# A change to a kernel

A Trainium2 kernel in raw Bass. Each change is traced through the code before it is run; then its result is given, and at the end why.

## The inputs

From the reference program:

~~~python
D_MODEL = 1024
BATCH = 1
SEQ = 512
DEPTH = 2
HEAD_DIM = 64
N_TOK_HEADS = 12
N_KV_HEADS = 3
GQA_GROUP = N_TOK_HEADS // N_KV_HEADS
N_MEM_HEADS = 4
N_MEM = 256
Q_W = N_TOK_HEADS * HEAD_DIM
KV_W = N_KV_HEADS * HEAD_DIM
QM_W = N_MEM_HEADS * HEAD_DIM
IN_W = Q_W + 2 * KV_W + QM_W
MIX_WIDTH = Q_W + QM_W
D_FF = -(-8 * D_MODEL // (3 * 256)) * 256
N_MIXERS = 3
BLOCK = 128
A_RADIUS = 128
C_GROUPS = ((128, 1), (512, 4), (2048, 16))
ROPE_THETA = 500000.0
ROPE_DIMS = HEAD_DIM // 4
AXIAL_THETA = 10000.0
GRID_W = 64
EPS = 1e-6
N_A = (DEPTH + 2) // N_MIXERS
N_B = (DEPTH + 1) // N_MIXERS
ATTN_SCALE = HEAD_DIM ** -0.5
DEPTH_2 = 1
RW_HEADS = 8
RW_HEAD_DIM = 64
RW_DIM = RW_HEADS * RW_HEAD_DIM
W_LORA = 64
A_LORA = 64
G_LORA = 128
GN_EPS = 64e-5
MLA_HEADS = 8
QK_NOPE = 64
QK_ROPE = 32
V_HEAD = 64
Q_LORA = 384
KV_LORA = 256
ROPE_THETA_2 = 10000.0
Q_BLOCK = 128
N_GROUPS = 4
EXPERTS_PER_GROUP = 8
N_EXPERTS = N_GROUPS * EXPERTS_PER_GROUP
TOP_K = 2
D_EXPERT = 256
def setup_inputs(seed=0):
    out = dict(first_inputs(seed))
    for name, value in second_inputs(seed + 1).items():
        if name != "x":
            out[name + "_2"] = value
    return out
def setup_inputs(seed=0):
    import zlib
    import numpy as np
    out = dict(_drawn_inputs(seed))
    spreads = {}
    factors = {'mem_norm_g': 2.865,
     'attn_sink': 8.0,
     'qk_norm_g': 7.762,
     'g_ffn_post': 2.87,
     'mix_norm_g_2': 5.446,
     'rw_w_up_2': 27.824,
     'rw_a0_2': 5.454,
     'rw_k_k_2': 24.824,
     'rw_k_a_2': 3.383,
     'rw_gn_w_2': 46.59,
     'rw_gn_b_2': 55.077,
     'mla_g_qa_2': 8.0,
     'mla_g_kva_2': 7.623,
     'ffn_norm_g_2': 14.521,
     'moe_b_group_2': 38.606,
     'moe_b_router_2': 44.701,
     'final_norm_g_2': 7.788}
    for name, (base, spread) in spreads.items():
        noise = np.random.default_rng([zlib.crc32(name.encode()), seed]).standard_normal(out[name].shape)
        drawn = base * np.exp(spread * noise) if base else spread * noise
        out[name] = __import__('jax').numpy.asarray(drawn.astype(out[name].dtype))
    for name, factor in factors.items():
        out[name] = (out[name] * factor).astype(out[name].dtype)
    return out
~~~

## The kernel

This version passes the check below. Parts that the changes do not touch are left out, as marked.

~~~python
from contextlib import ExitStack, nullcontext
import numpy as np
import concourse.bass as bass
from concourse import mybir
F32 = mybir.dt.float32
I32 = mybir.dt.int32
F32R = mybir.dt.float32r
U32 = mybir.dt.uint32
ALU = mybir.AluOpType
ACT = mybir.ActivationFunctionType
AX = mybir.AxisListType.X
P = 128
NT = 4
S = 512
D = 1024
NB = 24
# ... lines 17 to 21 left out
CONST = {}
def const_table():
    parts, at = [], [0]
# ... lines 25 to 49 left out
    up = lambda n: (sc // (2 * n) == tc // (2 * n)) & (sc % (2 * n) < n) & (tc % (2 * n) >= n)
# ... lines 51 to 85 left out
    last = None
class Mark:
    counting = True
    def __init__(self, sem, by, step=1):
        self.sem, self.by, self.step, self.n, self.at = sem, by, step, 0, {}
    def up(self, *name):
        self.n += self.step
        self.at[name] = self.n
        self.by.last = (self.sem, self.n)
        return self.sem, self.step
    def __getitem__(self, name):
        name = name if isinstance(name, tuple) else (name,)
        return self.sem, (self.at.get(name, self.step) if Mark.counting else self.at[name])
def build(nc, I, out, hn_scr, y_scr, x_scr, consts):
    with ExitStack() as ctx:
        marks = []
        def mark(name, by, step=1):
            marks.append(Mark(ctx.enter_context(nc.semaphore(name)), by, step))
            return marks[-1]
        pe, vec, act, pool, queue = [Order() for _ in range(5)]
        AR_N = 53200
        arena_at = -(-nc.sbuf_base // 32) * 32
        arena = ctx.enter_context(nc.sbuf_tensor("arena", [P, AR_N], F32))
        ps = [ctx.enter_context(nc.psum_tensor(f"ps{i}", [P, 512], F32))[:, :] for i in range(8)]
        def place(name, col, n, dt=F32):
            assert 0 <= col and col + n <= AR_N, (name, col, n)
            if dt == F32:
                return arena[:, col:col + n]
            return nc.alloc_sbuf_tensor_at(name, [P, n], dt, offset=arena_at + 4 * col)[:, :]
# ... lines 115 to 120 left out
        X = i4(Xf)
# ... lines 122 to 125 left out
        C = place("C", top, NCONST)
        k_ = lambda n: C[:, CONST[n][0]:CONST[n][1]]
        ident = k_("ident")
# ... lines 129 to 138 left out
        def small(n):
            stp[0] += n
            assert stp[0] <= 900
            return st[:, stp[0] - n:stp[0]]
        U0 = -(-(st0 + 900) // 8) * 8
# ... lines 144 to 157 left out
        def at(name, col, n):
            assert col + n <= 27648, name
            return place(name, U0 + col, n)
# ... lines 161 to 169 left out
        def bank(e, key, by, step, of=allb):
            b = of.ids[of.n % len(of.ids)]
            of.n += 1
            if freed[b] is not None:
                e.wait_ge(*freed[b][0][freed[b][1]])
            freed[b] = (by, step)
            key = key if isinstance(key, tuple) else (key,)
            assert key not in seat or not Mark.counting, key
            seat[key] = b
            return ps[b]
        held = lambda *key: ps[seat.get(key, 0) if Mark.counting else seat[key]]
        def mm(e, o, l, r, start, stop):
            return e.matmul(o, l, r, start=start, stop=stop, skip_group_check=True)
# ... lines 183 to 278 left out
        def a_norm_tile(e, tag, i):
            src, nt, D_, scr, g, dst = NORMS[tag]
            e.activation(scr(i), src(i), ACT.Square, scale=float(D_ ** -0.5), accum_out=NS[tag][0][:, i:i + 1]).then_inc(
# ... lines 282 to 325 left out
        def a_split(e, hi, view, *name):
            e.wait_ge(*v_half[name])
            e.activation(view(hi[1]), view(hi[0]), ACT.Copy).then_inc(*a_half.up(*name))
# ... lines 329 to 356 left out
        def a_mkv_bank(e, l, i):
            e.wait_ge(*p_mkv["mkv", l, i])
            bk = held("mkv", l, i)
            e.activation(KM[:, i, :], bk[:, 0:256], ACT.Copy).then_inc(*a_mkv.up("km", l, i))
            e.activation(VM[:, i, :], bk[:, 256:512], ACT.Copy).then_inc(*a_mkv.up("vm", l, i))
# ... lines 362 to 380 left out
        def a_mkv_turn(e, l, i, hp):
            e.wait_ge(*p_mkv["kms", l, i, hp])
            e.activation(KMS[:, :, 2 * hp:2 * hp + 2, i * P:(i + 1) * P], held("kms", l, i, hp).rearrange(
                "p (v h q) -> p v h q", v=2, h=2), ACT.Copy).then_inc(*a_mkv.up("kms", l, i, hp))
# ... lines 385 to 547 left out
        def a_qkv_bank(e, l, i, c):
            c0, n = CHUNKS[c]
            e.wait_ge(*p_qkv["qkv", l, i, c])
            e.activation(QKV[:, i, c0:c0 + n], held("qkv", l, i, c)[:, 0:n], ACT.Copy).then_inc(*a_qkv.up("out", l, i, c))
# ... lines 552 to 576 left out
        def v_head_norm(e, i):
# ... lines 578 to 586 left out
            e.tensor_scalar(ms, ms, 1 / 64.0, eps6, ALU.mult, ALU.add).then_inc(*v_qkv.up("mean", i))
# ... lines 588 to 603 left out
        def a_head_root(e, i):
            ms = TM[:, 0:15]
            e.wait_ge(*v_qkv["mean", i])
# ... lines 607 to 701 left out
        def a_divisors(e, u, last):
# ... lines 703 to 705 left out
            e.activation(RDEN, held("r", u["name"])[:, 0:256], ACT.Copy).then_inc(*a_att.up("r", u["name"]))
        def turned(u, k):
            return p_att[("turned", u["name"]) if k == u["n"] // P - 1 else ("t", u["name"], k)]
        def a_turns(e, u, old):
            if old:
                e.wait_ge(*p_att["pv", old])
            for k in range(u["n"] // P):
                if not on_vec(k):
                    e.wait_ge(*turned(u, k))
                    e.activation(u["pt"][:, k, :], held("t", u["name"], k), ACT.Copy).then_inc(*a_att.up("pt", u["name"], k))
# ... lines 716 to 781 left out
        def a_prepare(e, l, g, i):
# ... lines 783 to 786 left out
            e.activation(QST[:, gb, :, i * P:(i + 1) * P], held("q", l, g, i).rearrange("p (h q) -> p h q", h=4),
                         ACT.Copy).then_inc(*a_att.up("q", l, g, i))
            if g < 3:
                e.wait_ge(*p_att["k", l, g, i])
                e.activation(KST[:, gb, :, i * P:(i + 1) * P], held("k", l, g, i)[:, 0:256].rearrange(
                    "p (v q) -> p v q", v=2), ACT.Copy).then_inc(*a_att.up("k", l, g, i))
# ... lines 793 to 897 left out
        def v_post_step(e, tag, i, mean_beside=lambda: None, square_beside=lambda: None):
# ... lines 899 to 907 left out
            if i < NT:
                e.wait_ge(*g_pow[(*tag, i)])
                e.scalar_tensor_tensor(X[:, i], z["o"](i), RS[:, c], X[:, i], ALU.mult, ALU.add).then_inc(
# ... lines 911 to 915 left out
            if i < NT:
# ... lines 917 to 922 left out
                e.tensor_scalar(z["scr"](i), X[:, i], RS2[:, c], None, ALU.mult).then_inc(*v_post.up(*tag, "normed", i))
# ... lines 924 to 936 left out
        def a_post_step(e, tag, i):
            z = POST[tag]
            if i < NT:
                e.wait_ge(*v_post[(*tag, "sum", i)])
                e.wait_ge(*act.last)
                e.activation(z["junk"](i), X[:, i], ACT.Square, scale=1 / 32.0, accum_out=MS2[:, i:i + 1]).then_inc(
                    *a_post.up(*tag, "x", i))
            if i and z["split"]:
                hi = z["split"][0]
                for x in ((), (), (), range(NT))[i - 1] if tag == ("dn", 1) else (i - 1,):
                    e.wait_ge(*v_half[(*tag, x)])
                    e.activation(tile_of(x)(hi[1]), tile_of(x)(hi[0]), ACT.Copy).then_inc(*a_half.up(*tag, x))
# ... lines 949 to 1016 left out
        def a_o_high(e, l, i):
            e.wait_ge(*v_half["O", l, i])
            e.activation(tile_of(i)(T16r), tile_of(i)(T16f), ACT.Copy).then_inc(*a_half.up("O", l, i))
        def a_wo(e, l):
# ... lines 1021 to 1024 left out
            for k in range(4):
                e.wait_ge(*v_half["W", l, k])
                e.activation(WOH[l][k][1], WOH[l][k][0], ACT.Copy).then_inc(*a_half.up("W", l, k))
# ... lines 1028 to 1045 left out
        DN_K = [(0, 8), (8, 16), (16, 22)]
# ... lines 1047 to 1102 left out
        def p_down(e, l):
            tag = ("dn", l)
            def part(n, i, ks):
                q, h = n // 2, n % 2
                wv, ts = halves(DNJ(l, n)), slice(i * P, (i + 1) * P)
                for k in ks:
                    k_ = k - DN_K[q][0]
# ... lines 1110 to 1267 left out
        def a_columns(e):
            first = a_rows(e, 0)
            seen = 0
            for s4, (c0, nc_) in enumerate(ZC):
                for q in range(nc_):
# ... lines 1273 to 1281 left out
                    e.activation(ZI[:, c % 2, 1:513], held("z", c), ACT.Copy).then_inc(*a_z.up("zi", c))
# ... lines 1283 to 1340 left out
        def p_rows(e, j):
# ... lines 1342 to 1360 left out
            mm(e, bk, k_("bones"), T1, True, True).then_inc(*p_rw.up("bon", j))
            yield from (12, 13)
        def a_rows(e, j):
# ... lines 1364 to 1371 left out
            e.activation(T5, k0_, ACT.Copy, scale=gcol("rw_k_k_2")[:, js]).then_inc(*a_rw.up("kk1", j))
# ... lines 1373 to 1379 left out
            e.activation(T3, T1, ACT.Exp, scale=-1.0).then_inc(*a_rw.up("down", j))
# ... lines 1381 to 1387 left out
            e.wait_ge(*v_rw["at", j])
# ... lines 1389 to 1391 left out
        def v_rows(e, j):
# ... lines 1393 to 1399 left out
            e.tensor_tensor_scan(T1, k_("keep"), T0, 0.0, ALU.mult, ALU.add).then_inc(*v_rw.up("scan", j))
# ... lines 1401 to 1418 left out
            e.scalar_tensor_tensor(ARt[:, :, 0:128], v4(T0), -1.0, v4(T5), ALU.mult, ALU.mult).then_inc(*v_rw.up("at", j))
# ... lines 1420 to 1439 left out
        def p_group_norm(e, j):
            e.wait_ge(*v_rw["y", j, 1])
            bk = bank(e, ("mean", j), v_rw, ("yc", j), sideb)
            mm(e, bk, k_("bmean"), y_, True, True).then_inc(*p_rw.up("mean", j))
# ... lines 1444 to 1465 left out
        def v_group_norm(e, j):
            BON = SETS[j % 2][3]
            yield 1
            e.wait_ge(*p_rw["mean", j])
            e.tensor_tensor(yc, y_, held("mean", j), ALU.subtract).then_inc(*v_rw.up("yc", j))
# ... lines 1471 to 1527 left out
        def a_front(e, j):
# ... lines 1529 to 1531 left out
            for x, dst in enumerate((VT[j % 2], Kt, Bt)):
                e.wait_ge(*p_rw["T", j, x])
                e.activation(dst, v4(held("T", j, x)), ACT.Copy).then_inc(*a_rw.up("T", j, x))
# ... lines 1535 to 1537 left out
            e.activation(AU.rearrange("p (h m) n -> p m h n", h=2)[:, :, :, 0:64], halves_of(held("T", j, 3)), ACT.Copy).then_inc(
# ... lines 1539 to 1541 left out
            e.activation(AU[:, :, 64:128], i8(held("us", j)), ACT.Copy).then_inc(*a_rw.up("us", j))
            yield
        def v_front(e, j):
# ... lines 1545 to 1547 left out
            for mp in range(2):
                e.wait_ge(*p_rw["gm", j, mp])
                for hh in range(2):
                    e.tensor_tensor(GM[:, 4 * hh + 2 * mp:4 * hh + 2 * mp + 2, :],
                                    held("gm", j, mp, hh).rearrange("p (i n) -> p i n", i=2),
                                    k_("mgram").unsqueeze(1).broadcast_to((P, 2, 256)), ALU.mult).then_inc(
# ... lines 1554 to 1558 left out
            for hh in range(2):
                e.tensor_tensor(XX[:, 4 * hh:4 * hh + 4, 0:64], held("low", j, hh)[:, 0:256].rearrange("p (m n) -> p m n", m=4),
                                k_("low1").unsqueeze(1).broadcast_to((P, 4, 64)), ALU.mult).then_inc(*v_rw.up("low", j, hh))
            e.wait_ge(*v_rw["gm", j, 1, 1])
            e.tensor_tensor(XX[:, :, 64:128], GM[:, :, 0:64], k_("up1").unsqueeze(1).broadcast_to((P, 8, 64)), ALU.mult).then_inc(
# ... lines 1564 to 1566 left out
            e.tensor_tensor(XX.rearrange("p i (x n) -> p i x n", x=2), XX.rearrange("p i (x n) -> p i x n", x=2),
                            k_("ident64").unsqueeze(1).unsqueeze(1).broadcast_to((P, 8, 2, 64)), ALU.add).then_inc(
# ... lines 1569 to 1648 left out
        def a_middle(e, j):
            for lv in range(5):
                for q in range(2):
                    e.wait_ge(*p_rw["t1", j, lv, q])
                    e.activation(T1b[:, 4 * q:4 * q + 4, :], held("t1", j, lv, q)[:, 0:256].rearrange("p (i n) -> p i n", i=4),
                                 ACT.Copy).then_inc(*a_rw.up("t1", j, lv, q))
# ... lines 1655 to 1657 left out
            for q in range(2):
                e.wait_ge(*p_rw["pp", j, q])
                e.activation(PP[:, 4 * q:4 * q + 4, :], v4(held("pp", j, q)), ACT.Copy).then_inc(*a_rw.up("pp", j, q))
# ... lines 1661 to 1782 left out
        p_la, v_la, a_la = mark("la_bank", pe), mark("la_step", vec), mark("la_moved", act)
        KF = at("KF", 3200, 3072).rearrange("p (i h d) -> p i h d", i=4, h=8)
        YMT = k3(at("YMT", 6272, 2048))
        QS = at("QS", 8832, 3072).rearrange("p (i h d) -> p i h d", i=4, h=8)
        QTh, KTh = [at(n, c, 2048).rearrange("p (h t) -> p h t", h=4) for n, c in (("QTh", 11904), ("KTh", 13952))]
        VV = at("VV", 22016, 2048).rearrange("p (i h d) -> p i h d", i=4, h=8)
        TMP = at("TMP", 26112, 512)
        GX = both("GX", 0, 4096)
        YR = Z[:, 0:4, :]
        posf = small(4)
# ... lines 1793 to 1795 left out
        def v_angles(e):
# ... lines 1797 to 1806 left out
            e.tensor_tensor(a3(ang), posf.unsqueeze(2).broadcast_to((P, 4, 16)), k_("invf").unsqueeze(1).broadcast_to((P, 4, 16)),
# ... lines 1808 to 1810 left out
            e.tensor_scalar(nn, ang, float(1 / (2 * np.pi)), None, ALU.mult).then_inc(*mk)
# ... lines 1812 to 1819 left out
            c2 = float(np.float32(np.round((2 * np.pi - c1) * 2 ** 20) / 2 ** 20))
            c3 = float(2 * np.pi - c1 - c2)
# ... lines 1822 to 1836 left out
            e.tensor_scalar(nn, nn, -1.0, float(np.pi / 2), ALU.mult, ALU.add).then_inc(*mk)
# ... lines 1838 to 1890 left out
        def a_latent(e, other):
# ... lines 1892 to 1894 left out
            for name, dst, n in (("cq", CQ, 384), ("ck", CK, 288)):
                for i in range(NT):
                    if i % 2 == 0:
                        e.wait_ge(*p_la[name, i])
                        e.activation(dst[:, i, :], held(name, i)[:, 0:n], ACT.Copy).then_inc(*a_la.up(name, i))
# ... lines 1900 to 1907 left out
            for i in range(NT):
                e.wait_ge(*p_la["qu", i, 0])
                e.activation(QS[:, i, 0:4, :], held("qu", i, 0)[:, 0:384].rearrange("p (h d) -> p h d", h=4),
                             ACT.Copy).then_inc(*a_la.up("qu", i, 0))
            for i in range(NT):
                for h in range(2):
                    e.wait_ge(*p_la["kv", i, h])
                    b4 = held("kv", i, h).rearrange("p (h d) -> p h d", h=4)
                    e.activation(KF[:, i, 4 * h:4 * h + 4, 0:64], b4[:, :, 0:64], ACT.Copy).then_inc(*a_la.up("k", i, h))
                    e.activation(VV[:, i, 4 * h:4 * h + 4, :], b4[:, :, 64:128], ACT.Copy).then_inc(*a_la.up("v", i, h))
            for q in range(4):
                a_split(e, GX, chunk(1024 * q), "gx", q)
            for g in range(2):
                for s, dst in ((0, QTh), (1, KTh)):
                    for h in (0, 2):
                        e.wait_ge(*p_la["hT", g, s, h])
                        e.activation(dst[0:96, h, :], held("hT", g, s, h)[0:96, :], ACT.Copy).then_inc(
# ... lines 1925 to 1968 left out
        p_ga, v_ga, a_ga = mark("branch_bank", pe), mark("branch_step", vec), mark("branch_tanh", act)
        SG = at("SG", 12928, 2048).rearrange("p (b t) -> p b t", b=4)
        MH, ML = both("MH", U0 + 2048, 4096), both("ML", U0 + 8832, 4096)
        MT = k3(ML[0])
        HN = [at("HN0", 25600, 1024), PB2, at("HN2", 24576, 1024), at("HN3", 12928, 1024)]
        ms_n, rs_n = small(4), small(4)
        YLO = (both("YRL", U0, 2048), both("YML", U0 + 6272, 2048))
        YHI = [[both(f"YH{br}{k}", c, 512) for k, c in enumerate(cs)] for br, cs in enumerate((
            (U0 + 26624, U0 + 27136, U0 + 27648, U0 + 8320), (U0 + 26112, U0 + 24576, U0 + 25088, U0 + 25600)))]
# ... lines 1978 to 2075 left out
        p_ou, v_ou, a_ou = mark("out_bank", pe), mark("out_step", vec), mark("out_squared", act)
# ... lines 2077 to 2112 left out
        def v_out_stage(e):
# ... lines 2114 to 2116 left out
            for h in range(2):
                if h == 0:
                    v_take(e, OUTJ(1), 4096)
                for i in range(NT):
                    xs = X[:, i, 512 * h:512 * h + 512]
                    e.wait_ge(*p_ou["ou", h, i])
                    e.tensor_tensor(xs, xs, held("ou", h, i), ALU.add).then_inc(*v_ou.up("x", h, i))
                    if h:
# ... lines 2125 to 2128 left out
                        e.tensor_scalar(ms_n[:, c], ms_n[:, c], eps6, None, ALU.add).then_inc(*v_ou.up("mean", i))
                        e.wait_ge(*g_pow["hn", i])
                        e.tensor_scalar(HN[i], X[:, i], rs_n[:, c], None, ALU.mult).then_inc(*v_ou.up("hn", i))
# ... lines 2132 to 2136 left out
        def a_out_stage(e):
            a_take(e, OUTJ(1), 4096)
            for i in range(NT):
                e.wait_ge(*v_ou["x", 1, i])
                e.activation(HN[i], X[:, i], ACT.Square, scale=1 / 32.0, accum_out=ms_n[:, i:i + 1]).then_inc(*a_ou.up("sq", i))
# ... lines 2142 to 2147 left out
        p_ro, v_ro, a_ro = mark("router_bank", pe), mark("router_step", vec), mark("router_exp", act)
        RB = [at("RB0", 13952, 1408), at("RB1", 10368, 2560)]
# ... lines 2150 to 2159 left out
        TQ, POS = rbuf(1, 256, 2, 4), rbuf(1, 128, 4)
        CNT, XN, XEND, XSTA = [rbuf(1, 32) for _ in range(4)]
        OHP, OHB = at("OHP", 12928, 1024).rearrange("p (q i n) -> p q i n", q=2, i=4), rbuf(1, 192, 2, 4)
        C7, X7, XB = rbuf(1, 224), rbuf(1, 56).rearrange("p (j n) -> p j n", n=7), rbuf(1, 512)
        PS2, SQ2, G2, ISX, XB2, HX, HM, CM, CX, PRT, SLT = [rbuf(1, 8) for _ in range(11)]
        assert rp[0] <= 1408 and rp[1] <= 2560
        q4 = lambda ap: ap.rearrange("p (q i) -> p q i", q=2)
        ng, sg, gg, e2, w1, w2, dn = [small(4) for _ in range(7)]
# ... lines 2168 to 2173 stand in the diff
            e.wait_ge(*v_ou["h", i, 1])
            for k in range(8):
                t = mm(e, bk[:, 0:36], HT[:, k, i * P:(i + 1) * P], rw[:, k, :], k == 0, k == 7)
            t.then_inc(*p_ro.up("lg", i))
        def v_choose(e, i):
            def go(*name):
                e.wait_ge(*vec.last)
                return v_ro.up(*name)
            i4_, i32_ = k_("iota")[:, 0:4], k_("iota")[:, 0:32]
# ... lines 2183 to 2196 left out
            e.tensor_scalar(OG[:, i, :], i4_, F8[:, i, 0:1], None, ALU.is_equal).then_inc(*m)
            m = go()
            e.tensor_scalar(OM[:, i, :], OG[:, i, :], 1.0, -NEG, ALU.subtract, ALU.mult).then_inc(*m)
            e.tensor_tensor(g8(FMk[:, i, :]), g8(LG[:, i, :]), OG[:, i, :].unsqueeze(2).broadcast_to((P, 4, 8)),
                            ALU.mult).then_inc(*v_ro.up("own", i))
# ... lines 2202 to 2211 left out
            for q in range(2):
                e.tensor_scalar(OH[:, q, i, :], i32_, K2[:, 4 * q + i:4 * q + i + 1], None, ALU.is_equal).then_inc(
# ... lines 2214 to 2216 left out
        def p_router(e):
# ... lines 2218 to 2220 left out
            e.matmul(bk[:, 0:P], k_("triu"), MM_, start=True, stop=False, skip_group_check=True)
            for n in range(1, NT + 1):
                t = e.matmul(bk[:, 32 * n:160], k_("ones"), MM_[:, 0:NT + 1 - n, :], start=False, stop=n == NT,
# ... lines 2224 to 2235 left out
        def v_numbers(e, part, c0, n, read):
# ... lines 2237 to 2241 left out
            e.scalar_tensor_tensor(YPL[:, cs], k_("iota")[:, cs], 128.0, YPL[:, cs], ALU.mult, ALU.add).then_inc(
                *v_ro.up("y_block", c0))
            e.wait_ge(*vec.last)
            e.tensor_scalar(YIX[:, cs].bitcast(U32), YPL[:, cs], k_("tokid")[:, 0:1], 1024.0, ALU.add, ALU.add).then_inc(
# ... lines 2246 to 2253 left out
        def v_router(e):
# ... lines 2255 to 2265 left out
            def one_hot(part, q, c0, n, block):
                m = go("block", part, q)
                e.tensor_tensor(OHB[:, q, :, c0:c0 + n], k_("iota")[:, c0:c0 + n].unsqueeze(1).broadcast_to((P, NT, n)),
                                of(block, q, n), ALU.is_equal).then_inc(*m)
                m = go("ohb", part, q)
                e.tensor_tensor(OHB[:, q, :, c0:c0 + n], OHB[:, q, :, c0:c0 + n],
                                k_("tokid").unsqueeze(2).broadcast_to((P, NT, n)), ALU.mult).then_inc(*m)
            def one_hot_place(part, q, place_):
                e.tensor_tensor(OHP[:, q], k_("iota").unsqueeze(1).broadcast_to((P, NT, P)), of(place_, q, P),
                                ALU.is_equal).then_inc(*v_ro.up("ohp", part, q))
# ... lines 2276 to 2295 left out
            seven = k_("iota")[:, 1:8]
# ... lines 2297 to 2302 left out
            e.tensor_tensor_scan(XEND, k_("ones")[:, 0:32], XN, 0.0, ALU.mult, ALU.add).then_inc(*m)
# ... lines 2304 to 2313 left out
            e.tensor_tensor(PRT, PS2, G2, ALU.subtract).then_inc(*v_ro.up("within"))
# ... lines 2315 to 2319 left out
            e.scalar_tensor_tensor(CX, HX, -8.0, XB2, ALU.mult, ALU.add).then_inc(*m)
            e.tensor_tensor(HX, HX, HM, ALU.subtract).then_inc(*v_ro.up("hd"))
            m = go()
            e.scalar_tensor_tensor(CX, CX, 16.0, CM, ALU.add, ALU.subtract).then_inc(*m)
            e.tensor_tensor(HX, HX, ISX, ALU.mult).then_inc(*v_ro.up("hi"))
            m = go()
            e.tensor_tensor(CX, CX, ISX, ALU.mult).then_inc(*m)
            e.tensor_tensor(PRT, PRT, HX, ALU.add).then_inc(*v_ro.up("p1"))
            m = go()
            e.tensor_tensor(CX, CX, CM, ALU.add).then_inc(*m)
            e.tensor_tensor(PRT, PRT, HM, ALU.add).then_inc(*v_ro.up("p2"))
            m = go("place")
            e.tensor_scalar(PRT, PRT, 64.0, None, ALU.mult).then_inc(*m)
            for q in range(2):
                one_hot("more", q, 16, 8, CX)
            e.wait_ge(*p_ro["idx"])
            for q in range(2):
                one_hot_place("more", q, PRT)
        def v_router_end(e):
            def go(*name):
# ... lines 2340 to 2354 stand in the diff
            e.reciprocal(gg, sg).then_inc(*v_ro.up("gg"))
            e.wait_ge(*a_ro["e2"])
            e.tensor_scalar(w1, e2, 1.0, None, ALU.add).then_inc(*v_ro.up("w1"))
            m = go()
            e.reciprocal(w1, w1).then_inc(*m)
            m = go()
# ... lines 2361 to 2374 stand in the diff
        XG = [at("XG0", 25600, 1024), PB2]
        YB = [place("YB0", top + P + 2048, 1024), at("YB1", 24576, 1024)]
        XTm = [place(f"XTm{q}", top + P + 1024 * q, 1024).rearrange("p (k t) -> p k t", k=8) for q in range(2)]
# ... lines 2378 to 2383 stand in the diff
        def expert_weights(e, w, n, x):
            if n < 16:
                return w[expert_of(n, x)].rearrange("(p k) n -> p k n", p=P)
            j = n - 16 + 8 * x
            r = e.value_load(ebi[0:1, j:j + 1].bitcast(I32), min_val=0, max_val=31)
            return w[bass.ds(r, 1), :, :].rearrange("o (p k) n -> p (o k) n", p=P)
        def s_gate_up(e, u):
            if u >= RING:
                e.wait_ge(*p_mo["up", (u - RING) // 2])
            if u // 2 == LAST:
                s_gate_up_half(e, u, 0, d_gu[u % RING].up(u))
                return
            e.dma_start(WGU[u % RING].rearrange("p (k n) -> p k n", k=8), expert_weights(e, Wgu, u // 2, u % 2)).then_inc(
                *d_gu[u % RING].up(u))
        def s_gate_up_half(e, u, h, raised):
            ks = slice(4 * h, 4 * h + 4)
            e.dma_start(WGU[u % RING].rearrange("p (k n) -> p k n", k=8)[:, ks],
                        expert_weights(e, Wgu, u // 2, u % 2)[:, ks]).then_inc(*raised)
        def s_down(e, u):
            if u >= RING:
                e.wait_ge(*p_mo["down", (u - RING) // 2])
            e.dma_start(WDN[u % RING].rearrange("p (k n) -> p k n", k=2), expert_weights(e, Wdn, u // 2, u % 2)).then_inc(
                *d_dn[u % RING].up(u))
        def s_first_experts(e):
# ... lines 2408 to 2411 left out
            s_down(e, 0)
            s_down(e, 1)
# ... lines 2414 to 2417 left out
            s_down(e, 2)
            for u in (3, 4):
                s_gate_up(e, u)
                s_down(e, u)
# ... lines 2422 to 2425 left out
            e.wait_ge(*p_ro["more"])
            s_down(e, 5)
        def s_experts(e, n):
            for m in [n + 1] if n not in (15, NB - 1) else []:
                for u in (2 * m, 2 * m + 1):
                    if u >= RING:
                        s_gate_up(e, u)
# ... lines 2433 to 2440 stand in the diff
                for u in (32, 33):
                    s_gate_up(e, u)
            s_experts(e, n)
        def g_rows(e, n):
            if n >= 2:
                e.wait_ge(*p_mo["xT", n - 2, 1])
            if n == 16:
# ... lines 2448 to 2450 left out
        def p_expert_x(e, n):
            xg = XG[n % 2]
            for hf in range(2):
                bk = bank(e, ("xT", n, hf), v_mo, ("xT", n, hf))
# ... lines 2455 to 2457 left out
                t.then_inc(*p_mo.up("xT", n, hf))
        def v_expert_x(e, n):
            for hf in range(2):
                e.wait_ge(*p_mo["xT", n, hf])
                e.tensor_tensor(XTm[n % 2][:, 4 * hf:4 * hf + 4, :], k4(held("xT", n, hf)),
                                fg[:, 4 * hf:4 * hf + 4].unsqueeze(2).broadcast_to((P, 4, P)), ALU.mult).then_inc(
                    *v_mo.up("xT", n, hf))
# ... lines 2465 to 2473 stand in the diff
                e.wait_ge(*d_gu[u % RING][u])
            e.wait_ge(*v_mo["xT", n, 1])
            for k in range(8):
                for x in range(2):
                    if n == LAST and k == 4:
                        e.wait_ge(*d_half[x]["in"])
                    t = mm(e, bk[HALF[x], :], XTm[n % 2][:, k, HALF[x]], w[x][:, k, :], k == 0, k == 7)
            t.then_inc(*p_mo.up("up", n))
        def a_expert_up(e, n):
            e.wait_ge(*p_mo["up", n])
# ... lines 2484 to 2489 stand in the diff
            e.scalar_tensor_tensor(th, th, 1.0, bk[:, 0:256], ALU.add, ALU.mult).then_inc(*v_mo.up("silu", n))
            e.wait_ge(*vec.last)
            e.scalar_tensor_tensor(a, th, 0.5, bk[:, 256:512], ALU.mult, ALU.mult).then_inc(*v_mo.up("a", n))
        def p_expert_down(e, n):
            a, aT = ACTB[n % 2], AT_[n % 2]
            bk = bank(e, ("aT", n), a_mo, ("aT", n))
            e.wait_ge(*v_mo["a", n])
            for k in range(2):
                t = tr(e, bk[:, k * P:(k + 1) * P], a.rearrange("p (q k) -> p k q", k=2)[:, k, :])
            t.then_inc(*p_mo.up("aT", n))
            w = [WDN[(2 * n + x) % RING].rearrange("p (k n) -> p k n", k=2) for x in range(2)]
# ... lines 2501 to 2507 stand in the diff
                        t = mm(e, bk[HALF[x], :], aT[:, k, HALF[x]], w[x][:, k, 512 * h:512 * h + 512], k == 0, k == 1)
                t.then_inc(*p_mo.up(*(("down", n) if h else ("y", n))))
        def a_expert_down(e, n):
# ... lines 2511 to 2529 stand in the diff
            for n in range(n0, n1):
                expert and expert(e, n)
            for n in range(n0, min(n0 + 4, n1)):
                rows and rows(e, n)
            x and x(e, n0)
# ... lines 2535 to 2547 stand in the diff
                m.at["first",] = m.n
            e.wait_ge(*v_ro["eb"])
            e.wait_ge(*d_fill["all"])
            count = e.value_load(ebi[0:1, NX:NX + 1].bitcast(I32), min_val=0, max_val=NX)
            with e.If(count < 1):
                for m in ends:
                    e.wait_ge(m.sem, m.n)
                for m in own:
                    e.wait_ge(*m["first"])
                    e.sem_inc(m.sem, m.at.get(("last",), 0) - m.at["first",])
            with e.If(count > 0):
                blocks(e, 16, NB, **parts)
                for m in ends:
# ... lines 2561 to 2590 stand in the diff
                e.wait_ge(*a_fin["sq", i])
                e.tensor_scalar(ms_f[:, c], ms_f[:, c], eps6, None, ALU.add).then_inc(*v_fin.up("mean", i))
            def last(i):
# ... lines 2594 to 2615 stand in the diff
            last(2)
# ... lines 2617 to 2623 stand in the diff
            for i in range(NT):
                g_root(e, ms_f[:, i:i + 1], rs_f[:, i:i + 1], v_fin["mean", i], "final", i)
        def sync(e):
            for i in range(NT):
                e.dma_start(X[:, i], I["x"][0, i * P:(i + 1) * P, :]).then_inc(*d_x[i].up("all"))
            e.dma_start(C[:, 0:P], consts[:, 0:P]).then_inc(*d_first.up("ident"))
            rows, r0 = [], 0
            for name, l, n in GROWS:
# ... lines 2632 to 2660 left out
            for j in range(WOJ(0, 0), len(jobs)):
# ... lines 2662 to 2671 left out
                if j == ZJ[0] + 1:
                    e.wait_ge(*v_post["dn", 1, "sum", 3])
                    e.dma_start(x_scr.rearrange("(i p) d -> p i d", p=P), X).then_inc(*d_xio.up("out"))
            e.wait_ge(*p_ga["ga", 3, 1, 1])
            e.wait_ge(*d_xio["out"])
            e.dma_start(X, x_scr.rearrange("(i p) d -> p i d", p=P)).then_inc(*d_xio.up("in"))
# ... lines 2678 to 2680 left out
            for i in range(NT):
                e.wait_ge(*v_fin["out", i])
                e.dma_start(out_v[:, i, :], X[:, i, :]).then_inc(*d_out[i].up("all"))
            for i in range(NT):
                e.wait_ge(*d_out[i]["all"])
        def tensor(e):
# ... lines 2687 to 2703 left out
            experts(e, (p_mo,), x=p_expert_x, up=p_expert_up, down=p_expert_down)
            p_final(e)
        def vector(e):
# ... lines 2707 to 2724 left out
            experts(e, (v_mo,), x=v_expert_x, up=v_expert_up, down=v_expert_down)
            v_final(e)
        def scalar(e):
# ... lines 2728 to 2748 left out
            experts(e, (a_mo,), up=a_expert_up, down=a_expert_down)
            a_final(e)
        def gpsimd(e):
# ... lines 2752 to 2765 left out
            for i in range(NT):
                g_root(e, ms_n[:, i:i + 1], rs_n[:, i:i + 1], v_ou["mean", i], "hn", i)
# ... lines 2768 to 2770 left out
            experts(e, (), d_y, rows=g_rows, down=g_expert_out)
# ... lines 2772 to 2799 left out
def kernel(**inputs):
# ... lines 2801 to 2813 left out
    y_scr = nc.dram_tensor("y_scr", (NB * P, D), F32).ap()
# ... lines 2815 to 2818 left out
~~~

## The check

Each version is built for the chip and then run in the instruction-level simulator with its race detector on. The run must end, and the outputs must be finite and agree with the reference within bounds. A version can fail by a data race, a semaphore race, a deadlock, NaN or inf, wrong values, a read of memory that it has not written, or a refusal by the build. The simulator fills memory that was never written with NaN and refuses most reads of bytes that still belong to an earlier tile.

## Change 1, to the kernel above

~~~diff
--- before.py
+++ after.py
@@ -2168,6 +2168,7 @@
         slotu = small(8)
         IDX, YPL, YIX = small(24), small(24), small(24)
         PLM, PAST = small(8), small(8)
+        FL, PL, WM = small(8), small(8), small(8)
         ebf, ebi = small(16), small(24)
         def p_logits(e, i):
             bk = bank(e, ("lg", i), v_ro, ("lg", i))
@@ -2340,15 +2341,18 @@
                 e.wait_ge(*vec.last)
                 return v_ro.up(*name)
             e.scalar_tensor_tensor(SLT, CX, 128.0, PRT, ALU.mult, ALU.add).then_inc(*v_ro.up("place_row"))
+            e.tensor_scalar(FL, CX, float(LAST), None, ALU.is_equal).then_inc(*v_ro.up("in_last"))
             XB3 = XB[0:1, :].rearrange("p (b n) -> p b n", b=NX)
             e.tensor_tensor(XB3, XEND[0:1, :].unsqueeze(1).broadcast_to((1, NX, 32)),
                             k_("iota")[0:1, 0:NX].unsqueeze(2).broadcast_to((1, NX, 32)), ALU.is_le).then_inc(*v_ro.up("xb"))
             m = go()
             e.tensor_copy(slotu.bitcast(U32), SLT).then_inc(*m)
             e.tensor_reduce(ebf[0:1, 0:NX], XB3, AX, ALU.add).then_inc(*v_ro.up("xe"))
+            e.tensor_scalar(PL, FL, -65536.0, 65536.0, ALU.mult, ALU.add).then_inc(*v_ro.up("not_in_last"))
             m = go()
             e.tensor_scalar(ebf[0:1, 0:NX], ebf[0:1, 0:NX], 31.0, None, ALU.min).then_inc(*m)
             e.tensor_copy(ebi[0:1, NX:NX + 1].bitcast(I32), XEND[0:1, 31:32]).then_inc(*v_ro.up("count"))
+            e.tensor_tensor(PL, PL, PRT, ALU.add).then_inc(*v_ro.up("place_in_last"))
             m = go("eb")
             e.tensor_copy(ebi[0:1, 0:NX].bitcast(I32), ebf[0:1, 0:NX]).then_inc(*m)
             e.wait_ge(*a_ro["eg", 3])
@@ -2361,14 +2365,18 @@
             e.tensor_tensor(w1, w1, gg, ALU.mult).then_inc(*m)
             m = go("w")
             e.tensor_tensor(w2, w1, e2, ALU.mult).then_inc(*m)
+            e.wait_ge(*vec.last)
+            for q, w in enumerate((w1, w2)):
+                e.scalar_tensor_tensor(WM[:, 4 * q:4 * q + 4], FL[:, 4 * q:4 * q + 4], 1.0, w, ALU.is_lt, ALU.mult).then_inc(
+                    *v_ro.up("w_but_last", q))
+        p_fin, v_fin, a_fin = mark("final_bank", pe), mark("final_step", vec), mark("final_squared", act)
         p_mo, v_mo, a_mo = mark("moe_bank", pe), mark("moe_step", vec), mark("moe_moved", act)
-        RING = 6
+        RING, LAST = 6, 15
         d_gu = [mark(f"gate_up{i}_in", queue, 16) for i in range(RING)]
         d_dn = [mark(f"down{i}_in", queue, 16) for i in range(RING)]
         d_gat = [mark(f"rows{i}_in", queue, 16) for i in range(2)]
         d_y = [mark(f"block{i}_out", queue, 16) for i in range(2)]
         d_half = [mark(f"gate_up{i}_second_in", queue, 16) for i in range(2)]
-        LAST = 15
         WGU = [place("GU0", 16384, 4096), place("GU1", 8192, 4096), at("GU2", 20480, 4096),
                at("GU3", 15360, 4096), place("GU4", 12288, 4096), HTf]
         WDN = [at(f"DN{x}", c, 2048) for x, c in enumerate((0, 6272, 2048, 4096, 8320, 10368))]
@@ -2378,6 +2386,10 @@
         assert CONST["ident"] == (0, P) and P + 3072 <= NCONST
         ACTB, THm = [[at(f"{n}{q}", c + 256 * q, 256) for q in range(2)] for n, c in (("ACTB", 12928), ("THm", 13952))]
         AT_ = [at(f"AT{q}", 13440 + 256 * q, 256).rearrange("p (k t) -> p k t", k=2) for q in range(2)]
+        YL = [place("YL0", U0 + 27648, 512), at("YL1", 14464, 512)]
+        OHL = [ap.rearrange("p (i n) -> p i n", i=4) for ap in YL]
+        WL = [place(f"WLB{q}", U0 + c, 256).rearrange("p (i t) -> p i t", i=2) for q, c in enumerate((28160, 14976))]
+        y_two_before = lambda n: 13 if n == 17 else n - 2
         Wgu, Wdn = I["moe_w_gu_2"][0], I["moe_w_down_2"][0]
         HALF = (slice(0, 64), slice(64, 128))
         expert_of = lambda n, x: n + 16 * x
@@ -2433,8 +2445,11 @@
                 if m == LAST:
                     for x in range(2):
                         s_gate_up_half(e, 2 * m + x, 1, d_half[x].up("in"))
-            for u in (2 * n, 2 * n + 1):
+            for u in (2 * n, 2 * n + 1) if n != LAST - 1 else ():
                 if u >= RING:
+                    s_down(e, u)
+            if n == LAST - 2:
+                for u in (2 * n + 2, 2 * n + 3):
                     s_down(e, u)
         def s_more_experts(e, n):
             if n == 16:
@@ -2465,9 +2480,31 @@
             if n == 0:
                 v_router_end(e)
                 v_numbers(e, "more", 16, 8, "more_unused")
+            if n == 4:
+                v_last_places(e)
+        def v_last_places(e):
+            e.wait_ge(*v_ro["w_but_last", 1])
+            for q, w in enumerate((w1, w2)):
+                for i in range(NT):
+                    e.tensor_scalar(OHL[q][:, i], k_("iota"), PL[:, 4 * q + i:4 * q + i + 1], w[:, i:i + 1], ALU.is_equal,
+                                    ALU.mult).then_inc(*v_fin.up("own", q, i))
+        def p_last_places(e):
+            bk = bank(e, ("places",), a_fin, ("places", 1))
+            e.wait_ge(*v_fin["own", 1, 3])
+            for i in range(NT):
+                for q in range(2):
+                    t = mm(e, bk[:, i * P:(i + 1) * P], OHL[q][:, i], ident, q == 0, q == 1)
+            t.then_inc(*p_fin.up("places"))
+        def a_last_places(e):
+            e.wait_ge(*p_fin["places"])
+            for q in range(2):
+                e.activation(WL[q], held("places")[:, 256 * q:256 * q + 256].rearrange("p (i t) -> p i t", i=2),
+                             ACT.Copy).then_inc(*a_fin.up("places", q))
         def p_expert_up(e, n):
             if n == 0:
                 p_places(e, "more", 16, 8, "more_unused")
+            if n == 6:
+                p_last_places(e)
             bk = bank(e, ("up", n), v_mo, ("a", n))
             w = [WGU[(2 * n + x) % RING].rearrange("p (k n) -> p k n", k=8) for x in range(2)]
             for u in (2 * n, 2 * n + 1):
@@ -2484,6 +2521,8 @@
             if n == 0:
                 e.wait_ge(*a_ro["e2"])
             e.activation(THm[n % 2], held("up", n)[:, 0:256], ACT.Tanh, scale=0.5).then_inc(*a_mo.up("tanh", n))
+            if n == 6:
+                a_last_places(e)
         def v_expert_up(e, n):
             th, a, bk = THm[n % 2], ACTB[n % 2], held("up", n)
             e.wait_ge(*a_mo["tanh", n])
@@ -2501,7 +2540,7 @@
             for u in (2 * n, 2 * n + 1):
                 e.wait_ge(*d_dn[u % RING][u])
             for h in range(2):
-                bk = bank(e, ("y", n, h), *((v_mo if h else a_mo), ("y", n, h)))
+                bk = bank(e, ("y", n, h), *((v_mo if h and n != LAST else a_mo), ("y", n, h)))
                 e.wait_ge(*a_mo["aT", n])
                 for k in range(2):
                     for x in range(2):
@@ -2511,19 +2550,29 @@
             e.wait_ge(*p_mo["aT", n])
             e.activation(AT_[n % 2], held("aT", n)[:, 0:256].rearrange("p (k t) -> p k t", k=2), ACT.Copy).then_inc(
                 *a_mo.up("aT", n))
+            if n == LAST:
+                e.wait_ge(*p_mo["y", n])
+                e.activation(YL[0], held("y", n, 0), ACT.Copy).then_inc(*a_mo.up("y", n, 0))
+                e.wait_ge(*p_mo["down", n])
+                e.activation(YL[1], held("y", n, 1), ACT.Copy).then_inc(*a_mo.up("y", n, 1))
+                return
             if n >= 2:
-                e.wait_ge(*d_y[n % 2][n - 2])
+                e.wait_ge(*d_y[n % 2][y_two_before(n)])
             e.wait_ge(*p_mo["y", n])
             e.activation(YB[n % 2][:, 0:512], held("y", n, 0), ACT.Copy).then_inc(*a_mo.up("y", n, 0))
         def g_expert_out(e, n):
+            if n == LAST:
+                return
             e.wait_ge(*v_ro["y_place", 0 if n < 16 else 16])
             e.wait_ge(*a_mo["y", n, 0])
             e.wait_ge(*v_mo["y", n, 1])
             e.indirect_dma_start(y_scr, bass.IndirectOffsetOnAxis(ap=YIX[:, n:n + 1].bitcast(U32), axis=0), YB[n % 2], None,
                                  bounds_check=NB * P - 1, oob_is_err=False).then_inc(*d_y[n % 2].up(n))
         def v_expert_down(e, n):
+            if n == LAST:
+                return
             if n >= 2:
-                e.wait_ge(*d_y[n % 2][n - 2])
+                e.wait_ge(*d_y[n % 2][y_two_before(n)])
             e.wait_ge(*p_mo["down", n])
             e.tensor_copy(YB[n % 2][:, 512:1024], held("y", n, 1)).then_inc(*v_mo.up("y", n, 1))
         def blocks(e, n0, n1, x=None, up=None, down=None, rows=None, expert=None):
@@ -2535,13 +2584,16 @@
             up and up(e, n0)
             x and x(e, n0 + 1)
             for n in range(n0, n1):
+                if n == LAST - 1:
+                    down and down(e, n)
                 if n + 1 < n1:
                     up and up(e, n + 1)
                 if n + 2 < n1:
                     x and x(e, n + 2)
                 if rows and n + 4 < n1:
                     rows(e, n + 4)
-                down and down(e, n)
+                if n != LAST - 1:
+                    down and down(e, n)
         def experts(e, own, ends=(), **parts):
             blocks(e, 0, 16, **parts)
             for m in own:
@@ -2561,30 +2613,23 @@
                     e.wait_ge(m.sem, m.n)
             for m in own:
                 m.at["last",] = m.n
-        p_fin, v_fin, a_fin = mark("final_bank", pe), mark("final_step", vec), mark("final_squared", act)
         d_back = [mark(f"back{x}_in", queue, 16) for x in range(8)]
         d_out = [mark(f"out{i}", queue, 16) for i in range(NT)]
-        YG = [place(f"YG{q}", 8192 + 1024 * q, 1024) for q in range(8)]
+        YG = [at(f"YG{q}", (20480, 15360)[q // 4] + 1024 * (q % 4), 1024) for q in range(8)]
         out_v = out[0].rearrange("(i p) d -> p i d", p=P)
         ms_f, rs_f = small(4), small(4)
         def g_back(e):
-            e.wait_ge(*p_mo["down", NB - 1])
             for i in range(NT):
                 for q in range(2):
                     e.indirect_dma_start(YG[2 * i + q], None, y_scr, bass.IndirectOffsetOnAxis(
                         ap=slotu[:, 4 * q + i:4 * q + i + 1].bitcast(U32), axis=0)).then_inc(*d_back[2 * i + q].up("in"))
-        DW = [place(f"DW{i}", 16384 + P * i, P) for i in range(NT)]
         def p_final(e):
+            e.wait_ge(*a_fin["places", 1])
             for i in range(NT):
                 for h in range(2):
-                    bk = bank(e, ("fin", h, i), v_fin, ("y2", h, i))
-                    mm(e, bk, ident, X[:, i, 512 * h:512 * h + 512], True, False)
-            for i in range(NT):
-                e.wait_ge(*v_fin["diag", i])
-                e.wait_ge(*d_back[2 * i]["in"])
-                for h in range(2):
-                    mm(e, held("fin", h, i), DW[i], YG[2 * i][:, 512 * h:512 * h + 512], False, True).then_inc(
-                        *p_fin.up("y1", h, i))
+                    bk = bank(e, ("fin", h, i), v_fin, ("y3", h, i))
+                    e.wait_ge(*a_mo["y", LAST, h])
+                    mm(e, bk, WL[i // 2][:, i % 2], YL[h], True, True).then_inc(*p_fin.up("y3", h, i))
         def v_final(e):
             def mean(i):
                 c = slice(i, i + 1)
@@ -2594,22 +2639,24 @@
                 e.wait_ge(*g_pow["final", i])
                 e.scalar_tensor_tensor(X[:, i], X[:, i], rs_f[:, i:i + 1], ROW, ALU.mult, ALU.mult).then_inc(
                     *v_fin.up("out", i))
-            e.wait_ge(*p_mo["up", NB - 1])
-            for i in range(NT):
-                e.tensor_scalar(DW[i], ident, w1[:, i:i + 1], None, ALU.mult).then_inc(*v_fin.up("diag", i))
+            for i in range(NT):
+                for q in range(2):
+                    e.wait_ge(*d_back[2 * i + q]["in"])
+                    if q:
+                        e.wait_ge(*v_fin["y1", i])
+                    e.scalar_tensor_tensor(X[:, i], YG[2 * i + q], WM[:, 4 * q + i:4 * q + i + 1], X[:, i], ALU.mult,
+                                           ALU.add).then_inc(*v_fin.up(("y1", "y2")[q], i))
             e.wait_ge(*d_row["final"])
             for i in range(NT):
-                if i:
-                    if i >= 2:
-                        mean(i - 2)
-                        if i == 3:
-                            last(0)
-                e.wait_ge(*d_back[2 * i + 1]["in"])
+                if i >= 2:
+                    mean(i - 2)
+                    if i == 3:
+                        last(0)
+                e.wait_ge(*v_fin["y2", i])
                 for h in range(2):
                     c = slice(512 * h, 512 * h + 512)
-                    e.wait_ge(*p_fin["y1", h, i])
-                    e.scalar_tensor_tensor(X[:, i, c], YG[2 * i + 1][:, c], w2[:, i:i + 1], held("fin", h, i), ALU.mult,
-                                           ALU.add).then_inc(*v_fin.up("y2", h, i))
+                    e.wait_ge(*p_fin["y3", h, i])
+                    e.tensor_tensor(X[:, i, c], X[:, i, c], held("fin", h, i), ALU.add).then_inc(*v_fin.up("y3", h, i))
             mean(2)
             last(1)
             mean(3)
@@ -2617,7 +2664,7 @@
             last(3)
         def a_final(e):
             for i in range(NT):
-                e.wait_ge(*v_fin["y2", 1, i])
+                e.wait_ge(*v_fin["y3", 1, i])
                 e.activation(YG[2 * i + 1], X[:, i], ACT.Square, scale=1 / 32.0, accum_out=ms_f[:, i:i + 1]).then_inc(
                     *a_fin.up("sq", i))
         def g_final(e):
~~~

### Trace

1. The hunks, in order.
- Scalars `FL`, `PL`, `WM`: 24 more `small` columns.
- `v_router_end`: writes `FL` (`CX == 15`), `PL`, `WM`.
- `p_fin`, `v_fin`, `a_fin` and `LAST` move up.
- New `YL` (U0+27648, U0+14464), `OHL` as a view of `YL`, `WL` (U0+28160, U0+14976), `y_two_before`.
- `s_experts`: down weights of block 14 are issued at n = 13.
- `v_last_places` (n = 4), `p_last_places` and `a_last_places` (n = 6): bank "places".
- Block 15: both y banks are copied by ScalarE into `YL`; no scatter, no vector copy.
- `blocks`: `down(14)` comes before `up(15)`.
- `YG` moves to U0+20480 and U0+15360; `g_back` loses its wait; `DW` goes.
- Final stage: `WM`-weighted adds on VectorE, then `WL` × `YL` matmuls.

2. Router scalars. `FL` reads `CX` beside the existing `SLT` line. `PL` follows a `go()`, whose `wait_ge(*vec.last)` covers "xb" and so the earlier `FL`. `PL += PRT` follows the next `go()`. `WM` follows `e.wait_ge(*vec.last)`. `WM = (FL < 1) * w` is zero for block-15 choices. `PL` is `PRT` for those and 65536 + `PRT` otherwise, exact in fp32 and beyond `iota` 0..127. The total against `stp[0] <= 900` cannot be formed.

3. Addresses, relative to U0. `AT_[1]` ends at 13952, `THm` covers 13952–14464, `YL1` 14464–14976, `WL1` 14976–15232, `GU3` starts at 15360. These are disjoint. `YL0` is 27648–28160 and `WL0` 28160–28416. The printed lines reach 28160 (`YH`), so `WL0` needs U0 + 28416 ≤ 53200; the value of U0 cannot be formed from the printed lines. `YL1` and `WL1` lie in `RB0` (13952–15360). Which router buffers sit there is left out. `v_last_places` runs at `x(4)`, after ScalarE's "tanh" of blocks 0–3, and block 0 waits on `a_ro["e2"]`. The router is over by then.

4. `OHL` then `YL`. VectorE writes `OHL`; TensorE waits on `v_fin["own", 1, 3]`, the last of eight. ScalarE overwrites `YL` at block 15 after `p_mo["y", 15]`, a matmul later than the "places" matmuls, and matmuls complete in program order. That closes the overwrite.

5. Bank "places". For i = 0..3, q = 0 starts and q = 1 accumulates on columns 128i..128i+128. The Trainium skill, "PSUM — Partial Sum Buffer", states that a first matmul clears the bank's bits but not its data. Each group is finished before the next start, so the sums survive. The result is [slot, token], the `lhsT` that `p_final` needs, with out[token] = Σ weight × `YL[h]`. The release mark is `a_fin["places", 1]`. ScalarE reaches it after "tanh" 6, which needs only `up` 6, issued right after. No cycle forms before the rotation of banks returns.

6. Down-weight order. n = 13 issues u = 26..29, n = 14 none, n = 15 issues 30, 31. u = 28 waits on "down" 11, u = 30 on "down" 12. The queue order is: downs 26–29, gate-ups 30, 31 (waiting on "up" 12), downs 30, 31. All those marks precede on TensorE, so `down(14)` before `up(15)` is served. Slot counts of `d_dn` stay in order of u.

7. Reordered blocks. At n = 13: `up(14)`, `x(15)`, `down(13)`; n = 14: `down(14)`, `up(15)`; n = 15: `down(15)`. Every engine uses the same `blocks`, so the orders agree. `YB[0]` at 14 waits on `d_y[0][12]`; at 16 on 14. `d_y[1]` runs 13 then 17, and `y_two_before(17)` gives 13. The `y` bank h = 1 of block 15 is released by `a_mo["y", 15, 1]`, which ScalarE raises.

8. The removed wait in `g_back`. `YG0..3` now fill U0+20480..24576, exactly `GU2`; `YG4..7` fill 15360..19456, exactly `GU3`. The last static users are u = 26, 27 (26 % 6 = 2, 27 % 6 = 3), block 13. GpSimd has waited on the `d_y` ends, so on scatter 14, so on `a_mo["y", 14, 0]`, after "up" 13 on TensorE. With count > 0, u = 32, 33, 38, 39, 44, 45 use these slots; the last is block 22, and the ends cover the scatters of 22 and 23. With count < 1, are u = 32, 33 loaded anyway? `s_more_experts` issues them at `n == 16`, named as a per-block part, and `s_experts` skips the prefetch at n = 15; the queue's call is left out. The old `YG` covered slots 1 and 4 (block 15), which explains the old wait. The move makes it unnecessary.

9. Rows of block 15 in `y_scr`. Block 15 is no longer scattered. `slotu` holds `SLT = CX*128 + PRT`, so a token with `CX == 15` gathers a row that no scatter writes. `WM` is 0 there, and 0 × NaN is NaN on VectorE. Does anything write those rows first? `experts` holds `e.wait_ge(*d_fill["all"])`, a fill DMA waited on before the final stage. Its target is left out. A further point is `YIX = (iota*128 + YPL) + tokid + 1024` with `bounds_check=NB * P - 1`. The lines setting `YPL` and `CM` are left out. `CX` does index the blocks, since `one_hot("more", q, 16, 8, CX)` compares it with 16..23. In the passing code every gathered row was written by a scatter, so a fill of `y_scr` was not needed for the gather; `d_fill` may instead serve `hn_scr` or the padding rows. The printed lines show a gather from rows whose only printed writer is removed.

10. Is block 15 empty? It holds experts 15 and 31 (`n + 16 * x`). With 1024 choices over 32 experts, it is probably occupied, although `moe_b_router_2` and `moe_b_group_2` are scaled about 40×, which can starve an expert.

11. Empty slots of block 15. Weights of `WL` are zero there, so `YL` must be finite. The index of those rows in the `g_rows` gather comes from a one-hot sum; the lines are left out.

12. Final stage. The y1 write of `X[:, i]` is followed by a wait on `v_fin["y1", i]`, and "y3" comes after a wait on `v_fin["y2", i]`. `p_final` takes 8 banks, each waiting on its earlier release. One PSUM operand per `tensor_tensor` is legal. ScalarE writes `YG[2i+1]` after "y3", which follows its last read. The marks of `v_fin` and `p_fin` are raised outside the `If`.

13. Weighing. No race or cycle was found; the riskiest ordering, the gather into `GU2`/`GU3`, is closed by `for m in ends: e.wait_ge(m.sem, m.n)`. The open matter is step 9. If `d_fill` covers `y_scr`, the unscattered rows are finite and the version passes; otherwise the gather meets NaN. `d_fill["all"]` is awaited just before the conditional blocks and the gathers, and the masking by `WM` works only on finite rows. That placement fits neither reading decisively. On the printed lines alone, the rows of block 15 have no writer, and the gather meets NaN. The forecast is NaN, with a pass as the close alternative.

Verdict before the run: it produces NaN or inf (chance of passing: 45 in 100).

### Result

The version failed with a data race.

~~~text
RaceCondition: Single-core race (core 0)
WRITE(arena) without proper synchronization with prior op READ(arena) which is DVE instruction #1933, but this WRITE is only synchronized with DVE instructions through #1920.
Prior Instruction I-16463 : DVE TensorScalarPtr out=[dt.float32@arena_set+39624:[[53200, 128], [1, 128]]] in=[dt.float32@arena_set+23120:[[53200, 128], [1, 128]], dt.float32@arena_set+24659:[[53200, 128], [1, 1]], dt.float32@arena_set+24543:[[53200, 128], [1, 1]]] op0=AluOpType.is_equal reverse0=False op1=AluOpType.mult reverse1=False apply_transpose=False is_tensor_scalar_addr=False is_scalar_tensor_tensor=False is_tensor_tensor_scan=False negate_second_output=False  update:S[final_step]++1
Current Instruction I-18715 : ACT Activation wait:S[moe_bank]>=22 out=[dt.float32@arena_set+22656:[[53200, 128], [1, 512]]] in=[dt.float32@ps3_set:[[512, 128], [1, 512]], 0, 1, 0] func=ActivationFunctionType.Copy  update:S[moe_moved]++1
~~~

## Trying a fix

The earlier DVE instruction #1933 is an `OHL` line: it writes 128 columns and reads 128 columns from 23120, which is `iota`. The later ACT instruction copies a y bank to 22656..23168; counting `p_mo`, 22 is ("y", 2), so this is `YB[0]`. `YB0` is `top + P + 2048` for 1024 columns, so `top` is 20480 and `YB0` overlays the constants, `iota` included. Nothing in ScalarE's block 2 waits for `v_last_places` at `x(4)`; block 0 has already overwritten `iota` too. The change's late `k_("iota")` read is the fault, and a wait alone would leave wrong numbers. A copy taken at n = 0 is needed. `WL[0]` can hold it until ScalarE fills it, after TensorE's wait on the last `OHL`. Building `OHL` at n = 0 would risk `RB0` data.

~~~diff
--- before.py
+++ after.py
@@ -2481,11 +2481,13 @@
                 v_router_end(e)
                 v_numbers(e, "more", 16, 8, "more_unused")
+                e.tensor_copy(WL[0][:, 0], k_("iota")).then_inc(*v_fin.up("iota"))
             if n == 4:
                 v_last_places(e)
         def v_last_places(e):
             e.wait_ge(*v_ro["w_but_last", 1])
+            e.wait_ge(*v_fin["iota"])
             for q, w in enumerate((w1, w2)):
                 for i in range(NT):
-                    e.tensor_scalar(OHL[q][:, i], k_("iota"), PL[:, 4 * q + i:4 * q + i + 1], w[:, i:i + 1], ALU.is_equal,
+                    e.tensor_scalar(OHL[q][:, i], WL[0][:, 0], PL[:, 4 * q + i:4 * q + i + 1], w[:, i:i + 1], ALU.is_equal,
                                     ALU.mult).then_inc(*v_fin.up("own", q, i))
         def p_last_places(e):
~~~

The copy precedes VectorE's ("a", 0), which stands before the first write of `YB[0]` through ("aT", 0) and ("y", 0). The late reads then use columns that only `a_last_places` rewrites, after ("own", 1, 3). No new space or semaphore is needed. Left-out users of `WL[0]` are unlikely. The larger risk is a hidden second fault: unscattered rows of block 15 may hold NaN, or the moved `YG` may race. A pass is somewhat more likely than not. Chance of passing: 66 in 100.

The patched version passed the check.

The run confirms the copy and the late reads from `WL[0]`; the feared NaN and `YG` race did not appear. This was not run on a chip. The patch cures the fault: `OHL` now compares with the intact numbers. It adds one copy and a second use of `WL[0]`, and gives up no part of the change. That building `OHL` at n = 0 "would risk `RB0` data" was a guess at left-out lines.

## Why change 1 failed

The rule is the message's: a write must be ordered after an earlier read of the same bytes. A copy also has to be taken before the first write that replaces its source. The assert `CONST["ident"] == (0, P) and P + 3072 <= NCONST` keeps `ident` out of the reused columns, but not `iota`. Before the change the printed `iota` reads in `v_router_end` were safe, since they precede `v_mo["a", 0]`, on which block 0's copy depends. A chip is harmed too, by the code's order: `OHL` would compare `PL` with block outputs (not run).

The trace in hindsight. No step asked who writes the bytes under `k_("iota")` by the time of `x(4)`. Step 2 ("beyond `iota` 0..127") assumed the table intact, step 3 laid out only buffers relative to U0, and step 4 ("VectorE writes `OHL`") followed the output but not the inputs. The printed `XTm` and `YB0` give the reuse away; only the offset of `iota` is left out. Step 13 ("No race or cycle was found") carried this gap into the verdict and called the gather into `GU2`/`GU3` the riskiest ordering.

The forecast rested on step 9, "rows whose only printed writer is removed". The patched version keeps that gather and `WM` and gave finite outputs, so the NaN did not occur there. Whether those rows were filled beforehand or no choice fell in block 15 (step 10) cannot be told, since the lines that set the target of `d_fill` are left out.

In step 8, block 15 uses slots 0 and 1; slot 4 is u = 28, block 14.

To carry over. When a change adds a read of a constant at a later stage of a kernel with a hand-placed arena, check which buffers are placed over the constant table. The new read must come before the first write to the columns it reads, and each write to them must be ordered after the read; otherwise a copy of the constant elsewhere, taken before the first write, serves.
